# A change to a kernel

A Trainium2 kernel in raw Bass. Each change is traced through the code before it is run; then its result is given, and at the end why.

## The inputs

From the reference program:

~~~python
D_MODEL = 1024
BATCH = 1
SEQ = 256
DEPTH = 1
N_META = 16
NORM_EPS = 1e-6
DA_HEADS = 8
DA_HEAD_DIM = 64
DA_V_DIM = 2 * DA_HEAD_DIM
DA_QK = DA_HEADS * 2 * DA_HEAD_DIM
DA_V = DA_HEADS * DA_V_DIM
Q_BLOCK = 128
ALIBI_SLOPES = tuple(2.0 ** (-8.0 * (h + 1) / DA_HEADS) for h in range(DA_HEADS))
DN_HEADS = 8
DN_HEAD_DIM = 128
DN_QK = DN_HEADS * DN_HEAD_DIM
DN_V = DN_HEADS * DN_HEAD_DIM
DN_CONV = 4
DN_CHUNK = 64
N_GROUPS = 4
EXPERTS_PER_GROUP = 8
N_EXPERTS = N_GROUPS * EXPERTS_PER_GROUP
D_EXPERT = 256
TOP_K = 2
IN_SIZES = (DA_QK, DA_QK, DA_V, DN_QK, DN_QK, DN_V, DN_V, DN_HEADS, DN_HEADS, D_MODEL, D_MODEL)
IN_OFFSETS = tuple(int(s) for s in np.cumsum(IN_SIZES)[:-1])
W_IN_COLS = int(sum(IN_SIZES))
kernel_name = "hybrid_diffattn_gdn_hmoe_block"
F32 = jnp.float32
~~~

The reference program's inputs, by name, type and shape:

~~~text
x: float32 [1, 256, 1024]
meta_tokens: float32 [16, 1024]
norm1_w: float32 [1, 1024]
w_in: float32 [1, 1024, 9232]
lambda_q1: float32 [1, 64]
lambda_k1: float32 [1, 64]
lambda_q2: float32 [1, 64]
lambda_k2: float32 [1, 64]
da_subln_w: float32 [1, 128]
dn_conv_w: float32 [1, 4, 3072]
dn_A_log: float32 [1, 8]
dn_dt_bias: float32 [1, 8]
dn_norm_w: float32 [1, 128]
w_branch_attn: float32 [1, 1024, 1024]
w_branch_dn: float32 [1, 1024, 1024]
w_out: float32 [1, 1024, 1024]
norm2_w: float32 [1, 1024]
router_group_w: float32 [1, 1024, 4]
router_group_b: float32 [1, 4]
router_expert_w: float32 [1, 1024, 32]
router_expert_b: float32 [1, 32]
expert_w_gate: float32 [1, 32, 1024, 256]
expert_w_up: float32 [1, 32, 1024, 256]
expert_w_down: float32 [1, 32, 256, 1024]
final_norm_w: float32 [1024]
~~~

## The kernel

This version passes the check below. Parts that the changes do not touch are left out, as marked.

~~~python
from contextlib import ExitStack
import math
import concourse.bass as bass
from concourse import mybir
P = 128
D = 1024
NC = D // P
META = 16
SEQ = 256
L = META + SEQ
TT = SEQ // P
H = 8
# ... lines 13 to 15 left out
NEG = -1e30
CONV = 4
N_GROUPS, PER_GROUP, N_EXPERTS, D_EXPERT = 4, 8, 32, 256
EPB = 4
N_BATCH = N_EXPERTS // EPB
# ... lines 21 to 27 stand in the diff
I32 = mybir.dt.int32
ALU = mybir.AluOpType
ACT = mybir.ActivationFunctionType
AX = mybir.AxisListType.X
# ... lines 32 to 34 left out
TILES = [(kind, j) for kind in KINDS for j in range(8)]
FIRST = {kind: 8 * i for i, kind in enumerate(KINDS)}
SPLIT = [n for n, (kind, _) in enumerate(TILES) if kind not in ("ya", "out")]
AHEAD = 3
NSPLIT = AHEAD + 2
TSLOTS = 6
N_UNITS = len(TILES) // 2
V_NORM1, V_SUBLN, V_DNW, V_NORM2, V_CONV = 0, 8, 9, 10, 18
N_VEC = V_CONV + CONV * 3 * H
def hybrid_block(nc, x, meta_tokens, norm1_w, w_in, lambda_q1, lambda_k1, lambda_q2, lambda_k2, da_subln_w,
                 dn_conv_w, dn_A_log, dn_dt_bias, dn_norm_w, w_branch_attn, w_branch_dn, w_out, norm2_w,
                 router_group_w, router_group_b, router_expert_w, router_expert_b, expert_w_gate,
                 expert_w_up, expert_w_down, final_norm_w, out, dbg=None):
    with ExitStack() as ctx:
        def sem(name):
            return ctx.enter_context(nc.semaphore(name))
# ... lines 51 to 53 left out
        bank = [ctx.enter_context(nc.psum_tensor(f"bank{i}", [P, 512], F32)) for i in range(8)]
        top = [0]
        def at(start, *shape):
            n = math.prod(shape)
            ap = arena[:, start:start + n]
            if len(shape) == 2:
                return ap.rearrange("p (a b) -> p a b", b=shape[1])
            if len(shape) == 3:
                return ap.rearrange("p (a b c) -> p a b c", b=shape[1], c=shape[2])
            return ap
# ... lines 64 to 66 left out
        def new(*shape):
            start = top[0]
            top[0] += math.prod(shape)
            assert top[0] <= FLOATS, top[0]
            return at(start, *shape)
        ring = new(SLOTS, UNIT)
# ... lines 73 to 76 left out
        S = at(spare + 4 * SEQ, H, P)
        ident, ones, tri, strict, causal_add = (new(P) for _ in range(5))
# ... lines 79 to 89 left out
        ssq, rstd = new(4), new(4)
        NCOL = 2 * H + 1
        blog, alog, dtb, eA, beta, g, sp, tmp17 = (new(NCOL) for _ in range(8))
# ... lines 93 to 97 left out
        uT_start = top[0]
        new(2 * NC, L)
        uT_hi, uT_lo = rounded("uT_hi", uT_start, NC, L), rounded("uT_lo", uT_start + NC * L, NC, L)
        dqk_start = top[0]
        dqT, dkT = new(H, L), new(H, L)
        dv_start = top[0]
        dv_tok, dvT_meta, dkT_meta = new(TT, H, P), new(H, META), new(H, META)
        yaT_start = top[0]
# ... lines 106 to 109 left out
        v_meta = at(spare, H, P)
# ... lines 111 to 113 left out
        prob = at(dv_start, 2, 2, L)
        wT = new(2, 3, P)
        vtmp = new(2, L)
        osq = at(dv_start + H * P + 6 * P, SEQ)
        rs_rows = at(FLOATS - FLOATS % 8 - L, L)
# ... lines 119 to 124 left out
        xin = at(dqk_start, 3, D)
        vec_rows = at(dqk_start + 3 * D, P)
        w_ba = at(dqk_start + 3 * D + P, NC, 16)
        uT = rounded("uT", dv_start, NC, L, F32)
# ... lines 129 to 132 left out
        gateT = rounded("gateT", top[0], H, SEQ, F32)
        new(H * SEQ)
        gaT = new(H, SEQ)
        gbT = at(yaT_start, H, SEQ)
# ... lines 137 to 148 stand in the diff
        cum, comb, asg, rank, ovf = new(TT, 32), new(TT, 32), new(TT, 32), new(TT, 32), new(TT, 32)
        gsel, gd, pen, pen_cum = new(TT, 4), new(TT, 4), new(TT, 4), new(TT, 4)
        sc = new(12, TT)
        pick, pickw = new(TT, EPB, CAP), new(TT, EPB, CAP)
        pickT = new(TT, P)
# ... lines 154 to 171 stand in the diff
        xT_ready, uT_ready = sem("xT_ready"), sem("uT_ready")
        ba_ready, ba_meta_ready, ba_spread, ba_logits = sem("ba_ready"), sem("ba_meta_ready"), sem("ba_spread"), sem("ba_logits")
        g_exp, g_ready, gc_ready, gc_copied, gate_cols = sem("g_exp"), sem("g_ready"), sem("gc_ready"), sem("gc_copied"), sem("gate_cols")
        cols_dve, lam_dot, lam_exp = sem("cols_dve"), sem("lam_dot"), sem("lam_exp")
        tile_ready, tile_copied, mixed = sem("tile_ready"), sem("tile_copied"), sem("mixed")
        tr_ready, tr_copied = sem("tr_ready"), sem("tr_copied")
        qz_ready, scores_ready, biased, nmax_ready, exp_ready, w_ready = (sem("qz_ready"), sem("scores_ready"), sem("biased"), sem("nmax_ready"), sem("exp_ready"), sem("w_ready"))
        o_ready, osq_ready, oss_ready = sem("o_ready"), sem("osq_ready"), sem("oss_ready")
        conv_ready, csig, silu_ready, csq_ready, css_ready, rs_ready, qk_ready, spread_ready, o_copied = (sem("conv_ready"), sem("csig"), sem("silu_ready"), sem("csq_ready"), sem("css_ready"), sem("rs_ready"), sem("qk_ready"), sem("spread_ready"), sem("o_copied"))
        gate_ready = sem("gate_ready")
        w_hi_ready, w_lo_dve, w_lo_pool, u_hi, u_lo = sem("w_hi_ready"), sem("w_lo_dve"), sem("w_lo_pool"), sem("u_hi"), sem("u_lo")
        yd_hi_ready, yd_lo_ready = sem("yd_hi_ready"), sem("yd_lo_ready")
        dn_pe = [sem("dn_pe_a"), sem("dn_pe_b")]
        dn_dve = [sem("dn_dve_a"), sem("dn_dve_b")]
        dn_act = [sem("dn_act_a"), sem("dn_act_b")]
# ... lines 187 to 197 stand in the diff
        gu_used, down_used, pick_made, hid_step, f_step = sem("gu_used"), sem("down_used"), sem("pick_made"), sem("hid_step"), sem("f_step")
        f_in, f_h, f_sig, f_hT, f_y, f_acc, f_sum = (sem(n) for n in ("f_in", "f_h", "f_sig", "f_hT", "f_y", "f_acc", "f_sum"))
        ssq3_ready, var3_ready, rstd3_ready, out_ready = sem("ssq3_ready"), sem("var3_ready"), sem("rstd3_ready"), sem("out_ready")
        w_in_v = w_in[0].rearrange("(c p) n -> p c n", p=P)
# ... lines 202 to 205 left out
        w_down_r = expert_w_down[0].rearrange("e (p c) n -> p e (c n)", c=2)
        w_down_e = expert_w_down[0].rearrange("e (c p) n -> p e c n", p=P)
        f_down = ring[:, 2, :].rearrange("p (c n) -> p c n", c=2)
        def unit(u):
            return ring[:, u % TSLOTS, :].rearrange("p (c n) -> p c n", c=NC)
# ... lines 211 to 216 left out
        def split_source(eng, q):
            n = SPLIT[q]
            u, half = divmod(n, 2)
            eng.wait_ge(slot_in[u % TSLOTS], 16 * (u // TSLOTS + 1))
            if q >= NSPLIT:
                eng.wait_ge(tile_ready, SPLIT[q - NSPLIT] + 1)
            return unit(u)[:, :, half * P:(half + 1) * P]
        def split_high(q):
            nc.scalar.activation(w_hi[q % NSPLIT], split_source(nc.scalar, q), ACT.Copy).then_inc(w_hi_ready, 1)
        def split_low(eng, q):
            src = split_source(eng, q)
            eng.wait_ge(w_hi_ready, q + 1)
            eng.tensor_tensor(w_lo[q % NSPLIT], src, w_hi[q % NSPLIT].bitcast(F32), ALU.subtract).then_inc(
                w_lo_pool if low_by_pool(q) else w_lo_dve, 1)
        def splits_at(n):
            if n not in SPLIT:
                return []
            q = SPLIT.index(n)
            return [q + AHEAD] if q + AHEAD < len(SPLIT) else []
# ... lines 236 to 246 stand in the diff
            kind = TILES[n][0]
            same = [i for i in range(n + 1) if (TILES[i][0] in BY_DVE) == (kind in BY_DVE)]
            eng.wait_ge(mixed if kind in BY_DVE else tile_copied, len(same))
        ATT_UNITS = H * TT
# ... lines 251 to 257 left out
        def merge_rows(a, width):
            return a.unsqueeze(2).broadcast_to([P, a.shape[1], width])
# ... lines 260 to 267 left out
        TR_NO = {k: i for i, k in enumerate(TR)}
# ... lines 269 to 290 left out
        def done(engine, key, before=False):
# ... lines 292 to 294 left out
        def wait_step(eng, engine, key, before=False):
# ... lines 296 to 304 left out
        after = list(range(FIRST["yd"] - AFTER, FIRST["yd"]))
# ... lines 306 to 310 left out
        for i, group in enumerate(groups):
# ... lines 312 to 331 left out
        for i, n in enumerate(after):
            MIX_ORDER.append(("tile", n))
            BEHIND += [("split", n)] + ([("result", i)] if i < 2 else []) + [("tile", n)]
        block = ctx.enter_context(nc.Block())
        @block.sync
        def _(sp):
            for t in range(TT):
                sp.dma_start(xin[:, t, :], x[0, t * P:(t + 1) * P, :]).then_inc(x_in, 16)
            sp.dma_start(xin[0:META, 2, :], meta_tokens).then_inc(x_in, 16)
            for u in range(N_UNITS):
                kind, j = TILES[2 * u]
                if u >= TSLOTS:
                    n = 2 * (u - TSLOTS)
                    if n in SPLIT:
                        wait_split(sp, SPLIT.index(n))
                        wait_split(sp, SPLIT.index(n + 1))
                    else:
                        sp.wait_ge(tile_ready, n + 2)
                src = branch_v[kind] if kind in branch_v else w_in_v
                c0 = (0 if kind in branch_v else W_COL[kind]) + j * P
                sp.dma_start(unit(u), src[:, :, c0:c0 + 2 * P]).then_inc(slot_in[u % TSLOTS], 16)
                if u == TSLOTS - 1:
                    for i, v in enumerate((lambda_q1, lambda_k1, lambda_q2, lambda_k2)):
                        sp.dma_start(lam_in[:, i, :], row(v, 64)).then_inc(small_in, 16)
                    for t in range(TT):
                        sp.dma_start(dtb[:, t * H:(t + 1) * H], row(dn_dt_bias, H)).then_inc(small_in, 16)
                        sp.dma_start(eA[:, t * H:(t + 1) * H], row(dn_A_log, H)).then_inc(small_in, 16)
                if u == N_UNITS - 2:
                    sp.wait_ge(tile_ready, FIRST["gb"] + 8)
# ... lines 361 to 374 stand in the diff
                if s >= TSLOTS:
                    sp.wait_ge(tile_ready, FIRST["out"])
                elif n in SPLIT:
                    wait_split(sp, SPLIT.index(n))
                    wait_split(sp, SPLIT.index(n + 1))
                else:
                    sp.wait_ge(tile_ready, n + 2)
            out_slots = [u % TSLOTS for u in range(FIRST["out"] // 2, N_UNITS)]
            for s in range(SLOTS):
                if s not in out_slots:
# ... lines 385 to 414 stand in the diff
                with sp.Fori(0, N_EXPERTS) as e:
                    sp.wait_ge(combined, N_BATCH)
                    sp.wait_ge(f_y, e * 4 + 1)
                    sp.dma_start(ring[:, 0, :], w_gate_e[:, bass.ds(e, 1), :].rearrange("p a x -> p (a x)")).then_inc(f_in, 16)
                    sp.dma_start(ring[:, 1, :], w_up_e[:, bass.ds(e, 1), :].rearrange("p a x -> p (a x)")).then_inc(f_in, 16)
                    sp.dma_start(f_down, w_down_e[:, bass.ds(e, 1), :, :].rearrange("p a c f -> p (a c) f")).then_inc(f_in, 16)
            for t in range(TT):
                sp.wait_ge(out_ready, t + 1)
                sp.dma_start(out[0, t * P:(t + 1) * P, :], result[:, t, :]).then_inc(stored, 16)
            sp.wait_ge(stored, 16 * TT)
        @block.gpsimd
        def _(pool):
            n_step = [0]
            def link(ins):
                n_step[0] += 1
                ins.then_inc(pool_step, 1)
                pool.wait_ge(pool_step, n_step[0])
# ... lines 432 to 434 left out
            link(pool.memset(ones, 1.0))
            select(ident, ones, [[-1, P]], ALU.is_equal, 0.0, 0, 1).then_inc(ident_ready, 1)
# ... lines 437 to 444 left out
            select(tri, ones, [[1, P]], ALU.is_ge, 0.0, 0, -1)
            select(strict, ones, [[1, P]], ALU.is_gt, 0.0, 0, -1)
# ... lines 447 to 510 left out
            def dn(t, c, s):
# ... lines 512 to 516 left out
                every = lambda m: m.unsqueeze(1).broadcast_to([P, n, P])
# ... lines 518 to 526 left out
                    last = pool.tensor_tensor(w[4][:, 0:n, :], w[1][:, 0:n, :], every(off), ALU.mult)
                elif s == "q":
                    y = gateT[:, hs, t * P:(t + 1) * P]
                    last = pool.tensor_tensor(y, y, w[7][:, 0:n, :], ALU.mult)
                last.then_inc(dn_pool[c], 1)
# ... lines 532 to 547 stand in the diff
            pe.wait_ge(ident_ready, 1)
            for t in range(3):
                rows = P if t < TT else META
                pe.wait_ge(xn_ready, t + 1)
# ... lines 552 to 566 left out
            def tile(n):
                kind, j = TILES[n]
                u, half = divmod(n, 2)
# ... lines 570 to 573 left out
                else:
                    pe.wait_ge(slot_in[u % TSLOTS], 16 * (u // TSLOTS + 1))
# ... lines 576 to 709 left out
            def dn(t, c, s):
                w = work[c]
                X, Y, Z = (bank[2 + 3 * c + i][:, :].rearrange("p (h i) -> p h i", h=4) for i in range(3))
                n = 1 if t == "meta" else 4
                for engine in ("act", "dve", "pool"):
                    wait_step(pe, engine, (t, c, s), before=True)
# ... lines 716 to 806 left out
            def piece_turn(i):
                pe.wait_ge(mixed, 16 + 2 * (i + 1))
                if i >= 2:
                    pe.wait_ge(hT_ready, i - 1)
                for k in range(2):
                    for t in range(TT):
                        last = pe.transpose(bank[4 + i % 2][:, (2 * k + t) * P:(2 * k + t + 1) * P],
                                            h_tok[:, t, (2 * i + k) * P:(2 * i + k + 1) * P], ident)
                last.then_inc(hT_ps, 1)
            def piece_logits(i):
                pe.wait_ge(norms_in, 16 * 6)
                pe.wait_ge(hT_ready, i + 1)
                for c in (2 * i, 2 * i + 1):
                    last = pe.matmul(bank[6][0:36, 0:SEQ], r_w[:, c, :], u2T[:, c, :], start=(c == 0), stop=(c == NC - 1))
                if i == 3:
                    last.then_inc(lgT_ps, 1)
            def piece_seed(t, i):
                return pe.matmul(bank[2 * t + i // 2][:, (i % 2) * 256:(i % 2 + 1) * 256], ident,
                                 h_tok[:, t, i * 256:(i + 1) * 256], start=(i % 2 == 0), stop=False, skip_group_check=True)
# ... lines 826 to 841 left out
            for i in range(1, 4):
                last = piece_seed(0, i)
            last.then_inc(gathered, 1)
            pe.wait_ge(assigned, 1)
# ... lines 846 to 855 stand in the diff
                    for c in range(4 * group, 4 * group + 4):
                        for t in range(TT):
# ... lines 858 to 870 stand in the diff
                                         gate_up(e, odd)[:, c], start=(c == 0), stop=(c == NC - 1),
                                         tile_position=(0, CAP * e))
                last.then_inc(gu_used, 1)
                pe.wait_ge(picked, b + 1)
                pe.wait_ge(ov_flag, 1)
                for t in range(TT):
                    last = pe.transpose(bank[5][:, t * P:(t + 1) * P], pickw[:, t].rearrange("p e s -> p (e s)"), ident)
                last.then_inc(gathered, 1)
                pe.wait_ge(hid_ready, b + 1)
                for fc in range(2):
                    last = pe.transpose(bank[5][:, (2 + fc) * P:(3 + fc) * P], hid.rearrange("p (q c) -> p c q", c=2)[:, fc], ident)
# ... lines 882 to 893 stand in the diff
                    pe.wait_ge(down_a if half == 0 else down_d, b + 1)
                    for t in range(TT):
# ... lines 896 to 902 stand in the diff
            with pe.If(beyond > 0):
                for s in (f_y, f_hT, f_sum):
                    pe.sem_inc(s, 1)
                for t in range(TT):
                    for c in range(NC):
                        last = pe.transpose(bank[4 + 2 * t + c // 4][:, (c % 4) * P:(c % 4 + 1) * P],
                                            u2[:, t, c * P:(c + 1) * P], ident)
                last.then_inc(f_u2T_ps, 1)
                pe.wait_ge(f_u2T, 1)
                with pe.Fori(0, N_EXPERTS) as e:
                    pe.wait_ge(f_in, e * 48 + 48)
                    for fc in range(2):
                        pe.wait_ge(f_hT, e * 2 + fc + 1)
                        for k in range(2):
                            for c in range(NC):
                                last = pe.matmul(bank[4][:, k * SEQ:(k + 1) * SEQ], unit(k)[:, c, fc * P:(fc + 1) * P], u2T_all[:, c, :],
# ... lines 919 to 921 left out
                    for t in range(TT):
                        for half in range(2):
                            k = 2 * t + half
                            for fc in range(2):
                                last = pe.matmul(bank[5][:, :], fhT[:, fc, t * P:(t + 1) * P], f_down[:, fc, half * 512:(half + 1) * 512],
                                                 start=(fc == 0), stop=(fc == 1))
                            last.then_inc(f_y, 1)
                            pe.wait_ge(f_acc, e * 4 + k + 1)
                            last = pe.matmul(bank[k][:, :], ident, dsb[:, 0:512], start=False, stop=False, skip_group_check=True)
                            last.then_inc(f_sum, 1)
        @block.scalar
        def _(act):
# ... lines 934 to 936 left out
            act.dma_start(vec_rows[V_NORM2:V_NORM2 + 8, :], norm2_w[0].rearrange("(c p) -> c p", p=P)).then_inc(vec_in, 16)
# ... lines 938 to 940 left out
            def link(ins):
                n_step[0] += 1
                ins.then_inc(act_step, 1)
                act.wait_ge(act_step, n_step[0])
            act.wait_ge(x_in, 16 * 3)
            squares = at(zone, 3, D)
            for t in range(4):
# ... lines 948 to 950 left out
                if t:
# ... lines 952 to 954 left out
                    act.activation(rstd[0:rows, t - 1:t], rstd[0:rows, t - 1:t], ACT.Exp, scale=-0.5).then_inc(rstd_ready, 1)
            def decay_logs():
# ... lines 957 to 961 left out
                act.activation(sp, sp, ACT.Ln, bias=c_one).then_inc(g_exp, 1)
# ... lines 963 to 1015 left out
            for t in range(3):
                act.wait_ge(uT_ready, t + 1)
                act.activation(uT_hi[:, :, TOKENS[t]], uT[:, :, TOKENS[t]], ACT.Copy).then_inc(u_hi, 1)
# ... lines 1019 to 1055 left out
            def roots():
# ... lines 1057 to 1060 left out
                act.activation(rs_rows[0:NSS, :], rs_rows[0:NSS, :], ACT.Exp, scale=-0.5, bias=c_rs[0:NSS, :]).then_inc(rs_ready, 1)
# ... lines 1062 to 1082 left out
            def dn(t, c, s):
# ... lines 1084 to 1086 left out
                X, Y, Z = (bank[2 + 3 * c + i][:, :].rearrange("p (h i) -> p h i", h=4) for i in range(3))
# ... lines 1088 to 1104 left out
                elif s == "s5":
                    last = act.activation(w[2][:, 0:n, :], X[:, 0:n, :], ACT.Copy)
                elif s == "s7":
                    last = act.activation(w[0][:, 0:n, :], X[:, 0:n, :], ACT.Copy)
                elif s in ("x1", "x2", "x3"):
                    last = act.activation(w[5][:, 0:n, :], Z[:, 0:n, :], ACT.Copy)
                elif s == "w" and t != "meta":
                    last = act.activation(w[6][:, 0:n, :], X[:, 0:n, :], ACT.Copy, scale=-1.0)
                elif s == "v":
                    last = act.activation(w[5][:, 0:n, :], Z[:, 0:n, :], ACT.Copy)
                elif s == "m":
                    last = act.activation(S[:, 0:4, :], X, ACT.Copy)
                elif s == "o":
                    last = act.activation(w[6][:, 0:n, :], Y[:, 0:n, :], ACT.Square)
                elif s == "q":
                    link(act.activation(w[7][:, 0:n, :], Z[:, 0:n, :], ACT.Ln, scale=1.0 / P, bias=c_eps))
                    last = act.activation(w[7][:, 0:n, :], w[7][:, 0:n, :], ACT.Exp, scale=-0.5)
                last.then_inc(dn_act[c], 1)
            act.wait_ge(qk_ready, N_DN)
            for what, arg in BEHIND:
# ... lines 1125 to 1131 left out
                elif what == "result":
                    wait_step(act, "pool", (TT - 1, arg, "q"))
                    for part in RESULTS[arg]:
                        last = act.activation(yd_hi[part], gateT[part], ACT.Copy)
                    last.then_inc(yd_hi_ready, 1)
                else:
                    dn(*arg)
# ... lines 1139 to 1145 stand in the diff
            act.dma_start(r_b[:, 0:4], row(router_group_b, 4)).then_inc(norms_in, 16)
            act.dma_start(r_b[:, 4:36], row(router_expert_b, 32)).then_inc(norms_in, 16)
            def root(into, ready, src, k):
                link(act.activation(into[:, k:k + 1], src[:, k:k + 1], ACT.Ln))
                act.activation(into[:, k:k + 1], into[:, k:k + 1], ACT.Exp, scale=-0.5).then_inc(ready, 1)
            act.preload_act_table_set("natural_log_exp_and_others")
            for i in range(4):
                act.wait_ge(mixed, 16 + 2 * (i + 1))
                for t in range(TT):
                    last = act.activation(junk[:, t * 256:(t + 1) * 256] if i % 2 else junk[:, 512 + t * 256:768 + t * 256],
                                          h_tok[:, t, i * 256:(i + 1) * 256], ACT.Square, accum_out=ssq_part[:, t, i:i + 1])
                link(last)
            act.wait_ge(act_step, n_step[0])
            act.sem_inc(ssq2_ready, 1)
            act.wait_ge(var2_ready, 1)
# ... lines 1161 to 1168 stand in the diff
            act.activation(sc[:, 4, :], sc[:, 4, :], ACT.Exp).then_inc(r_exp, 1)
# ... lines 1170 to 1178 stand in the diff
                act.activation(dsb[:, 0:512], bank[6][:, :], ACT.Copy).then_inc(down_a, 1)
            beyond = act.value_load(ovi[0:1, 0:1], min_val=0, max_val=2 * SEQ)
            with act.If(beyond > 0):
                with act.Fori(0, N_EXPERTS) as e:
                    for fc in range(2):
                        act.wait_ge(f_h, e * 2 + fc + 1)
                        act.activation(ftmp, bank[4][:, 0:SEQ], ACT.Tanh, scale=0.5).then_inc(f_sig, 1)
                act.wait_ge(f_sum, N_EXPERTS * 4 + 1)
            act.preload_act_table_set("natural_log_exp_and_others")
            act.wait_ge(combined, N_BATCH)
            for t in range(TT):
                if t:
                    act.wait_ge(ssq3_ready, t)
                for half in range(2):
                    last = act.activation(junk[:, half * 512:(half + 1) * 512], bank[2 * t + half][:, :], ACT.Square,
                                          accum_out=sc[:, 8 + half, t:t + 1])
                last.then_inc(ssq3_ready, 1)
            for t in range(TT):
                act.wait_ge(var3_ready, t + 1)
                root(rstd, rstd3_ready, ssq, t)
        @block.vector
        def _(dve):
            n_step = [0]
            def link(ins):
                n_step[0] += 1
                ins.then_inc(dve_step, 1)
                dve.wait_ge(dve_step, n_step[0])
            def mark(ins):
                n_step[0] += 1
                ins.then_inc(dve_step, 1)
            def follow():
                dve.wait_ge(dve_step, n_step[0])
            tt, ts, stt = dve.tensor_tensor, dve.tensor_scalar, dve.scalar_tensor_tensor
            for t in range(4):
                if t < 3:
                    rows = P if t < TT else META
                    dve.wait_ge(ssq_ready, t + 1)
                    ts(ssq[0:rows, t:t + 1], ssq[0:rows, t:t + 1], 1.0 / D, EPS, ALU.mult, ALU.add).then_inc(var_ready, 1)
                if t:
                    rows = P if t - 1 < TT else META
                    dve.wait_ge(rstd_ready, t)
                    ts(xin[0:rows, t - 1, :], xin[0:rows, t - 1, :], rstd[0:rows, t - 1:t], None, ALU.mult).then_inc(xn_ready, 1)
            dve.wait_ge(vec_T, 1)
            dve.tensor_copy(vec[:, 0:V_CONV], bank[0][:, 0:V_CONV])
            ts(vec[:, V_CONV:N_VEC], bank[0][:, V_CONV:N_VEC], 0.5, None, ALU.mult).then_inc(vec_ready, 1)
            split_low(dve, 0)
            dve.wait_ge(vec_ready, 1)
            def low_of_tokens(t):
                dve.wait_ge(uT_ready, t + 1)
                dve.wait_ge(u_hi, t + 1)
                tt(uT_lo[:, :, TOKENS[t]], uT[:, :, TOKENS[t]], uT_hi[:, :, TOKENS[t]].bitcast(F32), ALU.subtract).then_inc(u_lo, 1)
# ... lines 1230 to 1266 left out
            def decays():
# ... lines 1268 to 1272 left out
                stt(g, sp, -1.0, eA, ALU.mult, ALU.mult).then_inc(g_ready, 1)
            def decay_sums():
# ... lines 1275 to 1278 left out
                tt(kdec, gc2[:, 1, :], gc2[:, 0, :], ALU.subtract).then_inc(gc_copied, 1)
# ... lines 1280 to 1314 left out
            def silu(c):
# ... lines 1316 to 1320 left out
                dst = dqT[:, c, :] if c < H else dkT[:, c - H, :] if c < 2 * H else a
                stt(dst, s_, 1.0, a, ALU.add, ALU.mult).then_inc(silu_ready, 1)
            def scale_by(i):
# ... lines 1324 to 1329 left out
                else:
                    dst = (dqT if i < H else dkT)[:, h, :]
# ... lines 1332 to 1335 left out
            def att_bias(i):
# ... lines 1337 to 1347 left out
                ts(nmax[:, i % 2, :], mx[:, i % 2, :], -SCALE, None, ALU.mult).then_inc(nmax_ready, 1)
# ... lines 1349 to 1405 left out
            def dn(t, c, s):
# ... lines 1407 to 1409 left out
                X, Y, Z = (bank[2 + 3 * c + i][:, :].rearrange("p (h i) -> p h i", h=4)[:, 0:1 if t == "meta" else 4, :] for i in range(3))
# ... lines 1411 to 1420 left out
                if s == "s0":
                    mask = causal_add16 if t == "meta" else causal_add
                    tt(b(0), X, mask.unsqueeze(1).broadcast_to([P, n, P]), ALU.add).then_inc(dec_masked[c], 1)
# ... lines 1424 to 1468 left out
            for what, arg in BEHIND:
# ... lines 1470 to 1475 left out
                elif what == "result":
                    wait_step(dve, "pool", (TT - 1, arg, "q"))
                    dve.wait_ge(yd_hi_ready, arg + 1)
                    for part in RESULTS[arg]:
                        last = tt(yd_lo[part], gateT[part], yd_hi[part].bitcast(F32), ALU.subtract)
# ... lines 1481 to 1483 left out
            def piece_out(i):
                dve.wait_ge(hT_ps, i + 1)
                tt(u2T[:, 2 * i:2 * i + 2, :], bank[4 + i % 2][:, :].rearrange("p (c i) -> p c i", c=2),
                   vec[:, V_NORM2 + 2 * i:V_NORM2 + 2 * i + 2].unsqueeze(2).broadcast_to([P, 2, SEQ]), ALU.mult).then_inc(hT_ready, 1)
# ... lines 1488 to 1494 left out
            dve.wait_ge(ssq2_ready, 1)
            link(dve.tensor_reduce(ssq[:, 0:TT], ssq_part, AX, ALU.add))
            ts(ssq[:, 0:TT], ssq[:, 0:TT], 1.0 / D, EPS, ALU.mult, ALU.add).then_inc(var2_ready, 1)
            dve.wait_ge(lgT_ps, 1)
            dve.tensor_copy(lgT[0:36, :], bank[6][0:36, 0:SEQ]).then_inc(lgT_ready, 1)
            dve.wait_ge(rstd2_ready, 1)
            dve.wait_ge(norms_in, 16 * 6)
            dve.wait_ge(logits_ready, 1)
            wide = lambda v, n: v.unsqueeze(2).broadcast_to([P, TT, n])
            sc_ = lambda i: sc[:, i, :]
            for t in range(TT):
# ... lines 1506 to 1512 stand in the diff
                link(dve.tensor_tensor_scan(flat(count), flat(keep), flat(equal), 0.0, ALU.mult, ALU.add))
                link(stt(into, count, 1.0, equal, ALU.is_equal, ALU.mult))
            link(tt(pen, lg[:, :, 0:4], wide(sc_(0), 4), ALU.is_equal))
            first(gsel, pen, 4)
            link(ts(pen, gsel, -1.0, -NEG, ALU.add, ALU.mult))
# ... lines 1518 to 1525 stand in the diff
            link(stt(me2, e1, 2 * NEG, me, ALU.mult, ALU.add))
            link(dve.tensor_reduce(sc_(2), me2, AX, ALU.max))
# ... lines 1528 to 1563 stand in the diff
                stt(sil, sil, 1.0, bank[4][:, 0:D_EXPERT], ALU.add, ALU.mult).then_inc(hid_step, 1)
                dve.wait_ge(hid_step, b + 1)
                stt(hid, sil, 0.5, bank[4][:, D_EXPERT:2 * D_EXPERT], ALU.mult, ALU.mult).then_inc(hid_ready, 1)
                dve.wait_ge(hidT_ps, b + 1)
# ... lines 1568 to 1581 stand in the diff
                        dve.wait_ge(f_sig, e * 2 + fc + 1)
                        stt(ftmp, ftmp, 1.0, bank[4][:, 0:SEQ], ALU.add, ALU.mult).then_inc(f_step, 1)
                        dve.wait_ge(f_step, e * 2 + fc + 1)
                        stt(fhT[:, fc, :], ftmp, 0.5, bank[4][:, SEQ:2 * SEQ], ALU.mult, ALU.mult).then_inc(f_hT, 1)
                    for t in range(TT):
                        for half in range(2):
                            k = 2 * t + half
                            dve.wait_ge(f_y, e * 4 + k + 2)
                            dve.wait_ge(f_sum, e * 4 + k + 1)
                            dve.tensor_scalar(dsb[:, 0:512], bank[5][:, :], ovf[:, t, bass.ds(e, 1)], None, ALU.mult).then_inc(f_acc, 1)
                dve.wait_ge(f_sum, N_EXPERTS * 4 + 1)
            for t in range(TT):
                dve.wait_ge(ssq3_ready, t + 1)
                link(tt(ssq[:, t:t + 1], sc[:, 8, t:t + 1], sc[:, 9, t:t + 1], ALU.add))
                ts(ssq[:, t:t + 1], ssq[:, t:t + 1], 1.0 / D, EPS, ALU.mult, ALU.add).then_inc(var3_ready, 1)
            for t in range(TT):
                dve.wait_ge(rstd3_ready, t + 1)
                for half in range(2):
                    cols = slice(half * 512, (half + 1) * 512)
                    last = stt(result[:, t, cols], bank[2 * t + half][:, :], rstd[:, t:t + 1], fnorm_b[:, cols], ALU.mult, ALU.mult)
                last.then_inc(out_ready, 1)
_INS = ['x', 'meta_tokens', 'norm1_w', 'w_in', 'lambda_q1', 'lambda_k1', 'lambda_q2', 'lambda_k2', 'da_subln_w',
        'dn_conv_w', 'dn_A_log', 'dn_dt_bias', 'dn_norm_w', 'w_branch_attn', 'w_branch_dn', 'w_out', 'norm2_w',
        'router_group_w', 'router_group_b', 'router_expert_w', 'router_expert_b', 'expert_w_gate', 'expert_w_up',
        'expert_w_down', 'final_norm_w']
_OUTS = [((1, SEQ, D), 'float32')]
# ... lines 1608 to 1625 left out
~~~

## The check

Each version is built for the chip and then run in the instruction-level simulator with its race detector on. The run must end, and the outputs must be finite and agree with the reference within bounds. A version can fail by a data race, a semaphore race, a deadlock, NaN or inf, wrong values, a read of memory that it has not written, or a refusal by the build. The simulator fills memory that was never written with NaN and refuses most reads of bytes that still belong to an earlier tile.

## Change 1, to the kernel above

~~~diff
--- before.py
+++ after.py
@@ -21,7 +21,7 @@
 CAP = P // EPB
 UNIT = 2048
 SLOTS = 12
-NEXTRA = 4
+TWINS = (0, 1, 2, 3, 4, 5, 8, 9)
 NSS = 3 * H
 F32 = mybir.dt.float32
 F32R = mybir.dt.float32r
@@ -137,12 +137,13 @@
         mixT = gaT
         um = at(zone + 8 * 512, H, P)
         h_tok = at(uT_start, TT, D)
-        u2_scaled_tok, u2T = at(dqk_start, TT, D), at(dqk_start + TT * D, NC, SEQ)
-        u2, u2T_all = at(dqk_start + TT * D, TT, D), at(dqk_start, NC, SEQ)
-        norm2_b, fnorm_b = at(dv_start, D), at(dv_start + D, D)
+        u2_start = uT_start + 2 * UNIT + UNIT + 288
+        u2T = at(u2_start, NC, SEQ)
+        u2, u2T_all = at(u2_start, TT, D), at(dqk_start, NC, SEQ)
         top[0] = zone + UNIT
-        r_w, r_b = at(uT_start + TT * D, NC, 36), at(uT_start + TT * D + NC * 36, 36)
-        junk = new(D)
+        r_w = at(uT_start + TT * D, NC, 36)
+        down_twin = [at(u2_start + TT * D, UNIT), at(uT_start, UNIT)]
+        r_b, norm2_pc = at(u2_start + TT * D + UNIT, 36), at(u2_start + TT * D + UNIT + 36, NC)
         lgT = new(SEQ)
         ssq_part = new(TT, 4)
         lg, me, me2, eq, e1, e2 = new(TT, 36), new(TT, 32), new(TT, 32), new(TT, 32), new(TT, 32), new(TT, 32)
@@ -154,18 +155,21 @@
         xg = new(NC, P)
         sil, hid, hidT = new(D_EXPERT), new(D_EXPERT), new(2, P)
         dsb = new(D)
+        junk = dsb
+        fnorm_b = new(D)
         ovcnt = new(2)
         ovi = new(1).bitcast(I32)
         ftmp = new(SEQ)
         fhT = new(2, SEQ)
-        result = u2_scaled_tok
         after_experts = -(-top[0] // 8) * 8
-        extra_pair = [at(yaT_start, 2, UNIT), at(after_experts, 2, UNIT)]
+        gate_up_twin = [at(yaT_start, 2, UNIT), at(after_experts, 2, UNIT), at(u2_start - 2 * UNIT, 2, UNIT)]
+        result = at(yaT_start, TT, D)
+        assert u2_start - 2 * UNIT >= uT_start + TT * D + NC * 36 and u2_start + TT * D + UNIT + 36 + NC <= yaT_start
         assert zone == yaT_start + UNIT and after_experts >= zone + 4096 and after_experts + 2 * UNIT <= FLOATS
         x_in, vec_in, wba_in, small_in = sem("x_in"), sem("vec_in"), sem("wba_in"), sem("small_in")
         h_in, norms_in, stored = sem("h_in"), sem("norms_in"), sem("stored")
         slot_in = [sem(f"slot_in{i}") for i in range(SLOTS)]
-        extra_in = [sem(f"extra_in{i}") for i in range(NEXTRA)]
+        twin_in = {i: sem(f"twin_in{i}") for i in TWINS}
         ident_ready, const_ready = sem("ident_ready"), sem("const_ready")
         vec_T, vec_ready = sem("vec_T"), sem("vec_ready")
         ssq_ready, var_ready, rstd_ready, xn_ready = sem("ssq_ready"), sem("var_ready"), sem("rstd_ready"), sem("xn_ready")
@@ -187,11 +191,11 @@
         dn_pool = [sem("dn_pool_a"), sem("dn_pool_b")]
         dec_masked = [sem("dec_masked_a"), sem("dec_masked_b")]
         dve_step, act_step, pool_step = sem("dve_step"), sem("act_step"), sem("pool_step")
-        ssq2_ready, var2_ready, rstd2_ready, u2_scaled, u2_ready, hT_ps, hT_ready = (
-            sem(n) for n in ("ssq2_ready", "var2_ready", "rstd2_ready", "u2_scaled", "u2_ready", "hT_ps", "hT_ready"))
+        ssq2_ready, var2_ready, rstd2_ready, u2_ready, hT_ps, hT_ready = (
+            sem(n) for n in ("ssq2_ready", "var2_ready", "rstd2_ready", "u2_ready", "hT_ps", "hT_ready"))
         lgT_ps, lgT_ready, f_u2T_ps, f_u2T = sem("lgT_ps"), sem("lgT_ready"), sem("f_u2T_ps"), sem("f_u2T")
         logits_ready, r_exp_in, r_exp, assigned, ranked, routed = (sem("logits_ready"), sem("r_exp_in"), sem("r_exp"), sem("assigned"), sem("ranked"), sem("routed"))
-        rank_ready, ovf_ready, ov_sum, ov_flag = sem("rank_ready"), sem("ovf_ready"), sem("ov_sum"), sem("ov_flag")
+        rank_ready, comb_ready, ovf_ready, ov_sum, ov_flag = sem("rank_ready"), sem("comb_ready"), sem("ovf_ready"), sem("ov_sum"), sem("ov_flag")
         picked, gathered, xg_a, xg_d, g_sig, hid_ready, hidT_ps, hidT_ready, down_a, down_d, combined = (
             sem(n) for n in ("picked", "gathered", "xg_a", "xg_d", "g_sig", "hid_ready", "hidT_ps", "hidT_ready",
                              "down_a", "down_d", "combined"))
@@ -236,11 +240,13 @@
         def row(v, n):
             return v.rearrange("a n -> (a n)").unsqueeze(0).broadcast_to([P, n])
         def pair_of(e, odd):
-            return extra_pair[e] if odd and 2 * e < NEXTRA else ring[:, 2 * e:2 * e + 2, :]
+            return gate_up_twin[e] if odd and 2 * e in TWINS else ring[:, 2 * e:2 * e + 2, :]
         def gate_up(e, odd):
             return pair_of(e, odd).rearrange("p m (c f) -> p c m f", c=NC)
-        def down_of(e):
-            return ring[:, NC + e, :].rearrange("p (c n) -> p c n", c=2)
+        def down_in(e, odd):
+            return down_twin[e] if odd and NC + e in TWINS else ring[:, NC + e, :]
+        def down_of(e, odd):
+            return down_in(e, odd).rearrange("p (c n) -> p c n", c=2)
         TOKENS = [slice(META + t * P, META + (t + 1) * P) for t in range(TT)] + [slice(0, META)]
         BY_DVE = ("ya", "yd", "out")
         def wait_tile_out(eng, n):
@@ -361,14 +367,14 @@
                     for t in range(TT):
                         sp.dma_start(h_tok[:, t, :], x[0, t * P:(t + 1) * P, :]).then_inc(h_in, 16)
             def load_unit(first_expert, odd, s):
-                signal = (extra_in if odd and s < NEXTRA else slot_in)[s]
+                signal = (twin_in if odd and s in TWINS else slot_in)[s]
                 if s < NC:
                     e, m = divmod(s, 2)
                     src = (w_gate_e, w_up_e)[m]
                     dst = pair_of(e, odd)[:, m, :]
                 else:
                     e = s - NC
-                    src, dst = w_down_r, ring[:, s, :]
+                    src, dst = w_down_r, down_in(e, odd)
                 sp.dma_start(dst, src[:, bass.ds(first_expert + e, 1), :].rearrange("p a x -> p (a x)")).then_inc(signal, 16)
             def wait_tiles(s):
                 n = 2 * (N_UNITS - TSLOTS + s)
@@ -385,30 +391,40 @@
                     wait_tiles(s)
                     load_unit(0, False, s)
             sp.wait_ge(mixed, 2 * NC)
-            for s in range(2):
+            for s in (0, 1, 4, 5):
                 load_unit(EPB, True, s)
-            for s in out_slots:
+            for i, s in enumerate(out_slots):
                 wait_tiles(s)
                 load_unit(0, False, s)
+                if i == 1:
+                    load_unit(EPB, True, NC)
             sp.wait_ge(tile_ready, len(TILES))
-            for s in range(2, NEXTRA):
+            for s in (2, 3):
                 load_unit(EPB, True, s)
-            def load_rest(first_expert, odd, used):
+            sp.wait_ge(gathered, 1)
+            sp.wait_ge(u2_ready, 1)
+            load_unit(EPB, True, NC + 1)
+            def load_shared(first_expert, odd, slots):
+                for s in slots:
+                    if s not in TWINS:
+                        load_unit(first_expert, odd, s)
+            def load_twins(first_expert, odd, slots):
+                for s in slots:
+                    if s in TWINS:
+                        load_unit(first_expert, odd, s)
+            def load_batch(first_expert, odd, used, ahead=False):
+                if not ahead:
+                    load_twins(first_expert, odd, range(NC))
                 sp.wait_ge(gu_used, used + 1)
-                for s in range(NEXTRA, NC):
-                    load_unit(first_expert, odd, s)
+                load_shared(first_expert, odd, range(NC))
+                if not ahead:
+                    load_twins(first_expert, odd, range(NC, SLOTS))
                 sp.wait_ge(down_used, 2 * used + 2)
-                for s in range(NC, SLOTS):
-                    load_unit(first_expert, odd, s)
-            def load_first(first_expert, odd):
-                for s in range(NEXTRA):
-                    load_unit(first_expert, odd, s)
+                load_shared(first_expert, odd, range(NC, SLOTS))
+            load_batch(EPB, True, 0, ahead=True)
             with sp.Fori(0, N_BATCH // 2 - 1) as pair:
-                load_rest((2 * pair + 1) * EPB, True, 2 * pair)
-                load_first((2 * pair + 2) * EPB, False)
-                load_rest((2 * pair + 2) * EPB, False, 2 * pair + 1)
-                load_first((2 * pair + 3) * EPB, True)
-            load_rest((N_BATCH - 1) * EPB, True, N_BATCH - 2)
+                load_batch((2 * pair + 2) * EPB, False, 2 * pair + 1)
+                load_batch((2 * pair + 3) * EPB, True, 2 * pair + 2)
             sp.wait_ge(ov_flag, 1)
             beyond = sp.value_load(ovi[0:1, 0:1], min_val=0, max_val=2 * SEQ)
             with sp.If(beyond > 0):
@@ -532,16 +548,10 @@
             for what, arg in BEHIND:
                 if what == "dn":
                     dn(*arg)
-            pool.wait_ge(norms_in, 16 * 6)
-            pool.wait_ge(lgT_ps, 1)
-            for t in range(TT):
-                pool.wait_ge(u2_scaled, t + 1)
-                pool.tensor_tensor(u2[:, t, :].rearrange("p (c q) -> p q c", c=NC),
-                                   u2_scaled_tok[:, t, :].rearrange("p (q c) -> p q c", c=NC),
-                                   norm2_b.rearrange("p (q c) -> p q c", c=NC), ALU.mult).then_inc(u2_ready, 1)
             pool.wait_ge(rank_ready, 1)
             pool.tensor_scalar(eq, rank, float(CAP), None, ALU.is_ge).then_inc(routed, 1)
             pool.wait_ge(routed, 1)
+            pool.wait_ge(comb_ready, 1)
             pool.tensor_tensor(ovf, eq, comb, ALU.mult).then_inc(ovf_ready, 1)
         @block.tensor
         def _(pe):
@@ -846,10 +856,16 @@
             pe.matmul(bank[7][:, 0:32], strict, asg[:, 0, :], start=True, stop=True)
             pe.matmul(bank[7][:, 32:64], ones, asg[:, 0, :], start=True, stop=False)
             pe.matmul(bank[7][:, 32:64], strict, asg[:, 1, :], start=False, stop=True).then_inc(ranked, 1)
-            pe.wait_ge(routed, 1)
-            pe.matmul(bank[5][:, 0:TT * 32], ones, eq.rearrange("p t k -> p (t k)"), start=True, stop=True).then_inc(ov_sum, 1)
             pe.wait_ge(u2_ready, TT)
-            def batch(pair, odd):
+            def wait_weights(pair, odd, s):
+                before = 16 * (N_UNITS // TSLOTS) if s < TSLOTS else 0
+                if s not in TWINS:
+                    pe.wait_ge(slot_in[s], (2 * pair + odd) * 16 + before + 16)
+                elif odd:
+                    pe.wait_ge(twin_in[s], pair * 16 + 16)
+                else:
+                    pe.wait_ge(slot_in[s], pair * 16 + before + 16)
+            def batch(pair, odd, first=False):
                 b = 2 * pair + odd
                 pe.wait_ge(pick_made, b + 1)
                 for group in range(2):
@@ -858,13 +874,13 @@
                             last = pe.matmul(bank[6 + group][:, (c % 4) * P:(c % 4 + 1) * P], u2[:, t, c * P:(c + 1) * P],
                                              pick[:, t].rearrange("p e s -> p (e s)"), start=(t == 0), stop=(t == TT - 1))
                     last.then_inc(gathered, 1)
+                    if first and group == 0:
+                        pe.wait_ge(routed, 1)
+                        pe.matmul(bank[5][:, 0:TT * 32], ones, eq.rearrange("p t k -> p (t k)"), start=True, stop=True).then_inc(ov_sum, 1)
                 pe.wait_ge(xg_a, b + 1)
                 pe.wait_ge(xg_d, b + 1)
                 for s in range(NC):
-                    if s < NEXTRA and odd:
-                        pe.wait_ge(extra_in[s], pair * 16 + 16)
-                    else:
-                        pe.wait_ge(slot_in[s], (pair if s < NEXTRA else b) * 16 + 16 * (N_UNITS // TSLOTS if s < TSLOTS else 0) + 16)
+                    wait_weights(pair, odd, s)
                 for c in range(NC):
                     for e in range(EPB):
                         last = pe.matmul(bank[4][CAP * e:CAP * (e + 1), :], xg[:, c, CAP * e:CAP * (e + 1)],
@@ -882,12 +898,12 @@
                 last.then_inc(hidT_ps, 1)
                 pe.wait_ge(hidT_ready, b + 1)
                 for e in range(EPB):
-                    pe.wait_ge(slot_in[NC + e], b * 16 + 16)
+                    wait_weights(pair, odd, NC + e)
                 for half in range(2):
                     for fc in range(2):
                         for e in range(EPB):
                             last = pe.matmul(bank[6 + half][CAP * e:CAP * (e + 1), :], hidT[:, fc, CAP * e:CAP * (e + 1)],
-                                             down_of(e)[:, fc, half * 512:(half + 1) * 512], start=(fc == 0), stop=(fc == 1),
+                                             down_of(e, odd)[:, fc, half * 512:(half + 1) * 512], start=(fc == 0), stop=(fc == 1),
                                              tile_position=(0, CAP * e))
                     last.then_inc(down_used, 1)
                 for half in range(2):
@@ -896,7 +912,9 @@
                         last = pe.matmul(bank[2 * t + half][:, :], pickT[:, t, :], dsb[:, half * 512:(half + 1) * 512],
                                          start=False, stop=False, skip_group_check=True)
                 last.then_inc(combined, 1)
-            with pe.Fori(0, N_BATCH // 2) as pair:
+            batch(0, 0, first=True)
+            batch(0, 1)
+            with pe.Fori(1, N_BATCH // 2) as pair:
                 for odd in range(2):
                     batch(pair, odd)
             beyond = pe.value_load(ovi[0:1, 0:1], min_val=0, max_val=2 * SEQ)
@@ -1139,7 +1157,7 @@
             for n in range(FIRST["yd"], len(TILES)):
                 for q in splits_at(n):
                     split_high(q)
-            act.dma_start(norm2_b, row(norm2_w, D)).then_inc(norms_in, 16)
+            act.dma_start(norm2_pc, norm2_w[0].rearrange("(p c) -> p c", c=NC)).then_inc(norms_in, 16)
             act.dma_start(fnorm_b, final_norm_w.unsqueeze(0).broadcast_to([P, D])).then_inc(norms_in, 16)
             act.dma_start(r_w[:, :, 0:4], router_group_w[0].rearrange("(c p) n -> p c n", p=P)).then_inc(norms_in, 16)
             act.dma_start(r_w[:, :, 4:36], router_expert_w[0].rearrange("(c p) n -> p c n", p=P)).then_inc(norms_in, 16)
@@ -1161,8 +1179,10 @@
             link(act.activation(rstd[:, 0:TT], ssq[:, 0:TT], ACT.Ln))
             act.activation(rstd[:, 0:TT], rstd[:, 0:TT], ACT.Exp, scale=-0.5).then_inc(rstd2_ready, 1)
             act.wait_ge(rstd2_ready, 1)
+            act.wait_ge(lgT_ps, 1)
             for t in range(TT):
-                act.activation(u2_scaled_tok[:, t, :], h_tok[:, t, :], ACT.Copy, scale=rstd[:, t:t + 1]).then_inc(u2_scaled, 1)
+                act.activation(u2[:, t, :].rearrange("p (c q) -> p q c", c=NC), h_tok[:, t, :].rearrange("p (q c) -> p q c", c=NC),
+                               ACT.Copy, scale=rstd[:, t:t + 1]).then_inc(u2_ready, 1)
             act.wait_ge(r_exp_in, 1)
             act.activation(gd, gd, ACT.Exp).then_inc(r_exp, 1)
             act.wait_ge(r_exp_in, 2)
@@ -1170,9 +1190,12 @@
             act.wait_ge(ov_sum, 1)
             link(act.activation(junk[:, 0:TT * 32], bank[5][:, 0:TT * 32], ACT.Copy, accum_out=ovcnt[:, 0:1]))
             act.activation(ovi, ovcnt[:, 0:1], ACT.Copy).then_inc(ov_flag, 1)
+            act.wait_ge(norms_in, 16 * 6)
             with act.Fori(0, N_BATCH) as b:
                 act.wait_ge(gathered, b * 3 + 2)
-                act.activation(xg[:, 0:4, :], bank[6][:, :].rearrange("p (c i) -> p c i", i=P), ACT.Copy).then_inc(xg_a, 1)
+                for c in range(4):
+                    last = act.activation(xg[:, c, :], bank[6][:, c * P:(c + 1) * P], ACT.Copy, scale=norm2_pc[:, c:c + 1])
+                last.then_inc(xg_a, 1)
                 act.wait_ge(gu_used, b + 1)
                 act.activation(sil, bank[4][:, 0:D_EXPERT], ACT.Tanh, scale=0.5).then_inc(g_sig, 1)
                 act.wait_ge(down_used, 2 * b + 1)
@@ -1506,7 +1529,6 @@
                 mark(stt(lg[:, t, :], bank[6][:, 256 + 64 * t:256 + 64 * t + 36], rstd[:, t:t + 1], r_b, ALU.mult, ALU.add))
             follow()
             link(dve.tensor_reduce(sc_(0), lg[:, :, 0:4], AX, ALU.max))
-            mark(tt(gd, lg[:, :, 0:4], wide(sc_(0), 4), ALU.subtract))
             def first(into, equal, n):
                 keep, count = (keep4, pen_cum) if n == 4 else (keep32, cum)
                 flat = lambda a: a.rearrange("p t k -> p (t k)")
@@ -1518,8 +1540,8 @@
             for t in range(TT):
                 last = tt(me[:, t, :].rearrange("p (g e) -> p g e", g=4), lg[:, t, 4:36].rearrange("p (g e) -> p g e", g=4),
                           pen[:, t, :].unsqueeze(2).broadcast_to([P, 4, PER_GROUP]), ALU.add)
-            last.then_inc(r_exp_in, 1)
-            dve.wait_ge(r_exp_in, 1)
+            mark(last)
+            follow()
             link(dve.tensor_reduce(sc_(1), me, AX, ALU.max))
             link(tt(eq, me, wide(sc_(1), 32), ALU.is_equal))
             first(e1, eq, 32)
@@ -1528,36 +1550,41 @@
             link(tt(eq, me2, wide(sc_(2), 32), ALU.is_equal))
             first(e2, eq, 32)
             tt(asg, e1, e2, ALU.add).then_inc(assigned, 1)
+            tt(gd, lg[:, :, 0:4], wide(sc_(0), 4), ALU.subtract).then_inc(r_exp_in, 1)
             tt(sc_(4), sc_(2), sc_(1), ALU.subtract).then_inc(r_exp_in, 1)
-            dve.wait_ge(r_exp, 1)
-            link(dve.tensor_reduce(sc_(5), gd, AX, ALU.add))
-            link(dve.reciprocal(sc_(5), sc_(5)))
-            dve.wait_ge(r_exp, 2)
-            link(ts(sc_(6), sc_(4), 1.0, None, ALU.add))
-            link(dve.reciprocal(sc_(6), sc_(6)))
-            link(tt(sc_(6), sc_(6), sc_(5), ALU.mult))
-            link(tt(sc_(7), sc_(6), sc_(4), ALU.mult))
-            link(tt(e1, e1, wide(sc_(6), 32), ALU.mult))
-            link(tt(e2, e2, wide(sc_(7), 32), ALU.mult))
-            link(tt(comb, e1, e2, ALU.add))
             dve.wait_ge(ranked, 1)
             link(ts(rank, bank[7][:, 0:64].rearrange("p (t k) -> p t k", t=TT), 1.0, None, ALU.add))
             link(tt(rank, rank, asg, ALU.mult))
             ts(rank, rank, -1.0, None, ALU.add).then_inc(rank_ready, 1)
             dve.wait_ge(rank_ready, 1)
-            with dve.Fori(0, N_BATCH) as b:
+            def make_pick(b):
                 dve.wait_ge(gathered, b * 3 + 1)
                 for t in range(TT):
                     last = tt(pick[:, t], slot_no.unsqueeze(1).broadcast_to([P, EPB, CAP]),
                               rank[:, t, bass.ds(b * EPB, EPB)].unsqueeze(2).broadcast_to([P, EPB, CAP]), ALU.is_equal)
                 last.then_inc(pick_made, 1)
                 dve.wait_ge(pick_made, b + 1)
+            def routing_weights():
+                dve.wait_ge(r_exp, 1)
+                link(dve.tensor_reduce(sc_(5), gd, AX, ALU.add))
+                link(dve.reciprocal(sc_(5), sc_(5)))
+                dve.wait_ge(r_exp, 2)
+                link(ts(sc_(6), sc_(4), 1.0, None, ALU.add))
+                link(dve.reciprocal(sc_(6), sc_(6)))
+                link(tt(sc_(6), sc_(6), sc_(5), ALU.mult))
+                link(tt(sc_(7), sc_(6), sc_(4), ALU.mult))
+                mark(tt(e1, e1, wide(sc_(6), 32), ALU.mult))
+                link(tt(e2, e2, wide(sc_(7), 32), ALU.mult))
+                tt(comb, e1, e2, ALU.add).then_inc(comb_ready, 1)
+                dve.wait_ge(comb_ready, 1)
+            def after_pick(b):
                 for t in range(TT):
                     last = tt(pickw[:, t], pick[:, t],
                               comb[:, t, bass.ds(b * EPB, EPB)].unsqueeze(2).broadcast_to([P, EPB, CAP]), ALU.mult)
                 last.then_inc(picked, 1)
                 dve.wait_ge(gathered, b * 3 + 3)
-                dve.tensor_copy(xg[:, 4:8, :], bank[7][:, :].rearrange("p (c i) -> p c i", i=P)).then_inc(xg_d, 1)
+                tt(xg[:, 4:8, :], bank[7][:, :].rearrange("p (c i) -> p c i", i=P),
+                   norm2_pc[:, 4:8].unsqueeze(2).broadcast_to([P, 4, P]), ALU.mult).then_inc(xg_d, 1)
                 dve.wait_ge(gathered, b * 3 + 4)
                 dve.tensor_copy(pickT, bank[5][:, 0:2 * P].rearrange("p (t i) -> p t i", t=TT))
                 dve.wait_ge(g_sig, b + 1)
@@ -1568,14 +1595,20 @@
                 dve.tensor_copy(hidT, bank[5][:, 2 * P:4 * P].rearrange("p (t i) -> p t i", t=2)).then_inc(hidT_ready, 1)
                 dve.wait_ge(down_used, 2 * b + 2)
                 dve.tensor_copy(dsb[:, 512:D], bank[7][:, :]).then_inc(down_d, 1)
+            make_pick(0)
+            routing_weights()
+            after_pick(0)
+            with dve.Fori(1, N_BATCH) as b:
+                make_pick(b)
+                after_pick(b)
             beyond = dve.value_load(ovi[0:1, 0:1], min_val=0, max_val=2 * SEQ)
             with dve.If(beyond > 0):
                 dve.wait_ge(ovf_ready, 1)
                 dve.wait_ge(f_u2T_ps, 1)
                 for t in range(TT):
                     for k in range(2):
-                        last = dve.tensor_copy(u2T_all[:, 4 * k:4 * k + 4, t * P:(t + 1) * P],
-                                               bank[4 + 2 * t + k][:, :].rearrange("p (c i) -> p c i", i=P))
+                        last = tt(u2T_all[:, 4 * k:4 * k + 4, t * P:(t + 1) * P], bank[4 + 2 * t + k][:, :].rearrange("p (c i) -> p c i", i=P),
+                                  norm2_pc[:, 4 * k:4 * k + 4].unsqueeze(2).broadcast_to([P, 4, P]), ALU.mult)
                 last.then_inc(f_u2T, 1)
                 with dve.Fori(0, N_EXPERTS) as e:
                     for fc in range(2):
~~~

### Trace

1. Hunks in diff order:
- `NEXTRA` becomes `TWINS = (0,1,2,3,4,5,8,9)`.
- Layout: `u2`, `u2T` at `u2_start`; `down_twin`, `gate_up_twin`, `r_b`, `norm2_pc`, `fnorm_b`, `junk`, `result` move.
- Semaphores: `twin_in`, `comb_ready` are added and `u2_scaled` is removed.
- SP: earlier loads, `load_batch`.
- Pool: norm multiply is gone; `comb_ready` wait is added.
- PE: `wait_weights`, `ov_sum` matmul moved inside batch 0, batches 0 and 1 peeled.
- ACT: `norm2_pc` load, `u2` written directly, `xg` scaled per chunk.
- DVE: `gd` moved, `routing_weights` after the first pick, `xg` multiply, batch 0 peeled.

2. Layout in floats from `uT_start`. `new(2 * NC, L)` is 4352, so `dqk_start` = 4352. `dqT`, `dkT` take 4352, so `dv_start` = 8704. `dv_tok` 2048 plus 128 plus 128 gives `yaT_start` = 11008. `h_tok` is 0..2048 and `r_w` 2048..2336. `u2_start` = 4096+2048+288 = 6432, so twin 2 is 2336..6432, `u2` and `u2T` 6432..8480, `down_twin[0]` 8480..10528, `r_b` to 10564, `norm2_pc` to 10572. Both sides of the new assert hold. `down_twin[1]` is 0..2048, exactly `h_tok`.

3. Is the tail larger? `junk = new(D)` goes and `fnorm_b = new(D)` comes, so `after_experts` stays equal. `fnorm_b` lies in the old scratch behind `zone`. Its DMA is issued after ACT has gone through `BEHIND`, including `wait_step(act, "pool", (TT - 1, arg, "q"))` for both results. Some overlapping names are not printed; nothing visible contradicts it.

4. Does `u2` overwrite `u2T` while the logits still read it? ACT now has `act.wait_ge(lgT_ps, 1)`, raised by the last logits matmul. PE matmuls complete in program order, so all eight chunks are read. Closed.

5. Weight of norm2. `u2[:, t]` at c*128+q receives `h_tok` column q*8+c. `norm2_pc[q, c]` holds weight q*8+c. After the gather, partition q of chunk c is that channel, so the scale in `xg` is right in both halves, and also in `u2T_all`. Loads: `norm2_pc`, `fnorm_b`, two `r_w`, two `r_b` make 96; ACT waits for 96 before its loop and DVE before the logits.

6. Early twin loads. Slots 0, 1, 4, 5 go out after `mixed` 16; twin 2 covers old `uT` and `dqT` bytes. The input projections finished before `tile_ready` `FIRST["gb"] + 8`, and the dn work precedes the mixed yd tiles. `r_w` ends at 2336, where twin 2 begins. `down_twin[0]` goes out at `i == 1`, over old `dkT`/`dv` bytes, and stops at `r_b`. No printed reader is still open.

7. `down_twin[1]`. SP code:
`sp.wait_ge(gathered, 1)`, `sp.wait_ge(u2_ready, 1)`, `load_unit(EPB, True, NC + 1)`.
The DMA writes all of 0..2048. Who reads `h_tok` late? PE's `piece_seed` and ACT's copies into `u2`. `gathered` 1 comes on the last `piece_seed(0, i)`, and PE order covers the earlier seeds.

8. Does `u2_ready` >= 1 cover ACT? The loop `for t in range(TT)` puts `.then_inc(u2_ready, 1)` on each trip: value 1 after t=0 (reads 0..1024), value 2 after t=1 (reads `h_tok[:, 1, :]`, 1024..2048). SP passes at 1, while ACT is still to read 1024..2048, and the DMA writes those bytes. PE by contrast waits for `TT`.

9. Could another edge cover t=1? SP's earlier waits are `mixed`, `tile_ready` and `gathered` 1. The last is incremented by PE before its printed `pe.wait_ge(u2_ready, TT)`. Lines 826 to 841 are left out, but nothing printed there depends on the t=1 copy. ACT gives nothing else to SP before the load. The Trainium skill's page on DMA says that any semaphore wait happens on the issuing sequencer before dispatch; here latency is not an order. The write is unordered with the read.

10. `load_batch` rotation. Batch 1 with `ahead=True` loads shared slots 6, 7 after `gu_used` 1 and 10, 11 after `down_used` 2. Pair 0: batch 2 refills ring slots 0..5 last read by batch 0, covered by `gu_used` 1; slots 8, 9 by `down_used` 2. Batch 3 refills the twins read by batch 1, covered by `gu_used` 2 and `down_used` 4. Last trip, pair 2, loads batches 6 and 7 likewise. Waits: twin `pair*16+16`, even slots `pair*16+before+16`, shared slots `b*16+before+16`; all match one load each.

11. Deadlock around `routed`? DVE raises `rank_ready` and `pick_made` 1 without `comb`; Pool raises `routed` before `comb_ready`; PE then raises `ov_sum`. ACT's `r_exp` waits 1 and 2 are fed by DVE before `ranked`. `gathered` is 1, then 2, 3, 4 for b=0, matching the DVE and ACT waits. No cycle.

12. Bank 5: the `ov_sum` matmul is read by ACT before `ov_flag`, which PE awaits before its transposes. `eq` is rewritten by Pool after `rank_ready`, later than the DVE reads. `result` over twin 0 is written after `combined` 8. `junk` on `dsb` is followed by DVE only through `down_used`, after ACT's steps. These hold.

13. Weighing: the only fault found is the SP load into `down_twin[1]` after `u2_ready` 1 instead of 2, unordered with ACT's read of `h_tok[:, 1, :]`. It occurs once on every run and the race detector should report it before values matter. The forecast is a data race in SBUF.

Verdict before the run: it fails with a data race (chance of passing: 7 in 100).

### Result

The version failed with a data race.

~~~text
RaceCondition: Single-core race (core 0)
WRITE(arena_49) without proper synchronization with prior op READ(arena_49) which is Activation instruction #432, but this WRITE is only synchronized with Activation instructions through #431. The current op is SDMA packets on HWDGE queue of SP (qSPDynamicHW) engines 0,1,2,3,4,5,6,7,8,9,10,11,12,13,14,15 (#80 on engine 0).
Prior Instruction I-5922 : ACT Activation out=[dt.float32@arena_49_set+34440:[[53100, 128], [1, 128], [128, 8]]] in=[dt.float32@arena_49_set+28008:[[53100, 128], [1, 1024]], 0, dt.float32@arena_49_set+26674:[[53100, 128], [1, 1]], 0] func=ActivationFunctionType.Copy  update:S[u2_ready]++1
Current Instruction I-328 :  SP DMACopy wait:S[u2_ready]>=1 out=[dt.float32@arena_49_set+26984:[[53100, 128], [1, 2048]]] in=[dt.float32@in_expert_w_down_dram_set+1310720:[[2048, 128], [1, 2048]]] queue=qSPDynamicHW mode=Copy oob_is_err=True cce_op=AluOpType.bypass single_packet=False ant_dge_precooked=True  update:S[twin_in9]+=16
~~~

## Trying a fix

Steps 7 to 9 found this. The message's offsets count floats: 28008 minus 26984 is 1024, so I-5922 reads `h_tok[:, 1, :]`, and I-328 fills `down_twin[1]` after `u2_ready` 1. SP must wait for the second increment; PE's wait already uses `TT`.

~~~diff
--- before.py
+++ after.py
@@ -403,5 +403,5 @@
                 load_unit(EPB, True, s)
             sp.wait_ge(gathered, 1)
-            sp.wait_ge(u2_ready, 1)
+            sp.wait_ge(u2_ready, TT)
             load_unit(EPB, True, NC + 1)
             def load_shared(first_expert, odd, slots):
~~~

With `TT` the load follows both ACT copies out of `h_tok`, and `gathered` 1 still covers PE's seeds. ACT reaches the second copy without needing anything from this load, so no cycle arises, and `twin_in` counts stay the same. What remains is a second fault that this one hid, for instance in the later `load_batch` refills or `result` over twin 0; steps 10 to 12 recount cleanly, so a pass is likely. Chance of passing: 88 in 100.

The patched version passed the check.

The run confirms that the one changed count closes the reported race and that no other fault surfaces; the patched version was not run on a chip. It cures the fault, giving up only the load's possible overlap with ACT's second copy. All twin buffers stay. That `gathered` 1 covers every seed is likely, since some seeds are in left-out lines. The forecast's "steps 10 to 12 recount cleanly" passes over wording slips in steps 10 and 11.

## Why change 1 failed

The deciding rule, from the code and the message: a wait must reach the count raised by the last reader of the overwritten bytes, unless another edge already orders that read first. `u2_ready` 1 stands for the first token tile alone, while the load covers both. Before the change no expert load was aimed at `h_tok`: the down weights went only to `ring`, and the extra pairs lay at `yaT_start` and `after_experts`.

The race could give wrong values on a chip too. The Trainium skill's architecture page says that engines run in parallel and are ordered only by semaphores, and expert weights landing early would corrupt `u2`. How often timing would hide it was not measured.

The trace in hindsight. The forecast was right. Step 8 decided it, and step 9's doubt about another ordering edge is settled by "only synchronized with Activation instructions through #431".

Four slips, none bearing on the result. Step 6, "twin 2 covers old `uT`": `uT` lies at `dv_start` 8704; floats 2336 to 6432 cover parts of `uT_lo` and `dqT`. Step 9, "SP's earlier waits are `mixed`, `tile_ready` and `gathered` 1": the list leaves out the `wait_split` calls; they concern the weight splits, and ACT issues its part of those before either copy into `u2`. Step 10, "even slots `pair*16+before+16`": that wait belongs to every slot in `TWINS` in even batches; slots 6 and 10 use `b*16+before+16`. Step 11, "ACT's `r_exp` waits 1 and 2": ACT waits on `r_exp_in`.

Steps 3, 6 and 7 leaned partly on left-out lines. The patched version's pass agrees with their conclusions.

To carry over. When a prefetch is moved into a buffer that another engine reads in a loop with one increment per trip, compare the DMA's byte range with each trip's read and require the semaphore value of the last trip that overlaps it, unless another wait already orders the load after that trip.
